# A change to a kernel

A Trainium2 kernel in raw Bass. Each change is traced through the code before it is run; then its result is given, and at the end why.

## The inputs

From the reference program:

~~~python
D_MODEL = 1024
BATCH = 1
SEQ = 512
DEPTH = 2
N_MIXERS = 2
NORM_EPS = 1e-6
MLA_HEADS = 8
MLA_Q_LORA = 384
MLA_KV_LORA = 256
MLA_NOPE = 128
MLA_ROPE = 64
MLA_V = 128
ROPE_THETA = 10000.0
ATTN_QBLOCK = 128
HG_HEADS = 8
HG_DK = D_MODEL // HG_HEADS
HG_DV = D_MODEL // HG_HEADS
HG_CHUNK = 64
PEER_HEADS = 8
PEER_NKEYS = 128
PEER_EXPERTS = PEER_NKEYS * PEER_NKEYS
PEER_QDIM = 256
PEER_HALF = PEER_QDIM // 2
PEER_TOPK = 16
PEER_TBLOCK = 128
kernel_name = 'hybrid_mla_hgrn2_peer'
_drawn_inputs = setup_inputs
def setup_inputs(seed: int = 0) -> dict:
    key = jax.random.key(seed)
    ks = jax.random.split(key, 20)
    n_a = (DEPTH + N_MIXERS - 1) // N_MIXERS
    n_b = DEPTH // N_MIXERS
    F = HG_HEADS * HG_DK
    E = HG_HEADS * HG_DV
    def nrm(k, shape, scale):
        return jax.random.normal(k, shape, jnp.float32) * scale
    def gain(k, shape):
        return 1.0 + 0.02 * jax.random.normal(k, shape, jnp.float32)
    return {
        'x': nrm(ks[0], (BATCH, SEQ, D_MODEL), 1.0),
        'positions': jnp.broadcast_to(jnp.arange(SEQ, dtype=jnp.int32), (BATCH, SEQ)),
        'ln_mix': gain(ks[1], (DEPTH, D_MODEL)),
        'ln_ffn': gain(ks[2], (DEPTH, D_MODEL)),
        'ln_final': gain(ks[3], (D_MODEL,)),
        'mla_w_in': nrm(ks[4], (n_a, D_MODEL, MLA_Q_LORA + MLA_KV_LORA + MLA_ROPE), D_MODEL ** -0.5),
        'mla_q_norm': gain(ks[5], (n_a, MLA_Q_LORA)),
        'mla_w_q_up': nrm(ks[6], (n_a, MLA_Q_LORA, MLA_HEADS * (MLA_NOPE + MLA_ROPE)), MLA_Q_LORA ** -0.5),
        'mla_kv_norm': gain(ks[7], (n_a, MLA_KV_LORA)),
        'mla_w_kv_up': nrm(ks[8], (n_a, MLA_KV_LORA, MLA_HEADS * (MLA_NOPE + MLA_V)), MLA_KV_LORA ** -0.5),
        'mla_w_out': nrm(ks[9], (n_a, MLA_HEADS * MLA_V, D_MODEL), (MLA_HEADS * MLA_V) ** -0.5),
        'hg_w_in': nrm(ks[10], (n_b, D_MODEL, 2 * F + 2 * E), D_MODEL ** -0.5),
        'hg_lb': nrm(ks[11], (DEPTH, F), 0.5),
        'hg_out_norm': gain(ks[12], (n_b, E)),
        'hg_w_out': nrm(ks[13], (n_b, E, D_MODEL), E ** -0.5),
        'peer_w_q': nrm(ks[14], (DEPTH, D_MODEL, PEER_HEADS * PEER_QDIM), D_MODEL ** -0.5),
        'peer_sub_keys': nrm(ks[15], (DEPTH, PEER_HEADS, 2, PEER_NKEYS, PEER_HALF), PEER_HALF ** -0.5),
        'peer_u': nrm(ks[16], (DEPTH, PEER_EXPERTS, D_MODEL), D_MODEL ** -0.5),
        'peer_v': nrm(ks[17], (DEPTH, PEER_EXPERTS, D_MODEL), (PEER_HEADS * PEER_TOPK) ** -0.5),
    }
def setup_inputs(seed=0):
    import zlib
    import numpy as np
    out = dict(_drawn_inputs(seed))
    spreads = {}
    factors = {'ln_mix': 3.158,
     'ln_ffn': 41.147,
     'ln_final': 9.027,
     'mla_q_norm': 8.0,
     'mla_kv_norm': 8.0,
     'hg_out_norm': 18.052}
    for name, (base, spread) in spreads.items():
        noise = np.random.default_rng([zlib.crc32(name.encode()), seed]).standard_normal(out[name].shape)
        drawn = base * np.exp(spread * noise) if base else spread * noise
        out[name] = __import__('jax').numpy.asarray(drawn.astype(out[name].dtype))
    for name, factor in factors.items():
        out[name] = (out[name] * factor).astype(out[name].dtype)
    return out
~~~

## The kernel

This version passes the check below. Parts that the changes do not touch are left out, as marked.

~~~python
from contextlib import ExitStack
import numpy as np
import concourse.bass as bass
from concourse import mybir
ALU = mybir.AluOpType
ACT = mybir.ActivationFunctionType
AX = mybir.AxisListType
F32 = mybir.dt.float32
F32R = mybir.dt.float32r
BF16 = mybir.dt.bfloat16
F16 = mybir.dt.float16
I32 = mybir.dt.int32
U32 = mybir.dt.uint32
P = 128
SEQ, DM = 512, 1024
TT = SEQ // P
KC = DM // P
HEADS = 8
EPS = 1e-6
Q_LORA, KV_LORA, NOPE, ROPE = 384, 256, 128, 64
QC, VC = Q_LORA // P, KV_LORA // P
Q_TILES = HEADS + HEADS * ROPE // P
PARTNER = [lane ^ 16 for lane in range(32)]
ATT_SCALE = float(NOPE + ROPE) ** -0.5
THETA = 10000.0
# ... lines 26 to 31 stand in the diff
SMALLEST_F = 2.0 ** -63
INV_2PI = 1.0 / (2.0 * np.pi)
ROUNDER = 12582912.0
TWO_PI = [6.28125, 0.0019350051879882812]
TWO_PI.append(2.0 * np.pi - TWO_PI[0] - TWO_PI[1])
PI_BELOW = 3.1415925
RING = 4
APART = 2
AFTER_VALUES = (TT - 1, *range(TT - 1))
GF = 4
GG = NKEYS // GF
DENSE_T = TT - 1
D = DENSE_T * P
FAR = TT - 1
QUADS = D // 4
HALF_QUADS = 8
HALF_TOK = 4 * HALF_QUADS
HALVES = QUADS // HALF_QUADS
ROWS = 6
EARLY_ROWS = 4
FIRST_GATHER = 12
FIRST_DVE_LOW = 36
ROUTES_AT = 38
FIRST_QUAD, END_QUAD = 41, 118
FAR_STEPS = NKEYS - 6
STREAM = [("z", 6), ("q_up", 5), ("k_up", 2), ("v_up", 2), ("mla_out", 8),
          ("pq0", 16), ("u0", NKEYS), ("v0", NKEYS),
          ("hg_q", 8), ("hg_f", 8), ("hg_i", 8), ("hg_g", 8), ("hg_out", 8),
          ("pq1", 16), ("u1", NKEYS), ("v1", NKEYS)]
BASE, N_TILES = {}, 0
for _name, _n in STREAM:
    BASE[_name] = N_TILES
    N_TILES += _n
C_ID, C_ONE, C_IOTA, C_CAUSAL, C_INV, C_SGN, C_COLS = 0, 128, 256, 384, 512, 513, 514
G_NAMES = [("mix0", KC), ("ffn0", KC), ("mix1", KC), ("ffn1", KC), ("q", QC), ("kv", VC), ("out", KC),
           ("lb0", KC), ("lb1", KC)]
G_AT, G_COLS = {}, 0
for _name, _n in G_NAMES:
    G_AT[_name] = G_COLS
    G_COLS += _n
ARENA = 26304
M_LEVEL, M_IOTA, M_PAIR, M_COLS = SEQ, SEQ + 8 * P, SEQ + 9 * P, SEQ + 9 * P + 2 * TOPK
GATE_UNIT = 4096.0
def quads_before(tile):
    return QUADS * min(max(tile - FIRST_QUAD, 0), END_QUAD - FIRST_QUAD) // (END_QUAD - FIRST_QUAD)
def dots_before(tile):
    first = FIRST_DVE_LOW - RING + 1
    return HK * min(max(tile - first, 0), NKEYS - first) // (NKEYS - first)
def dots_done_by(count):
    return next(t for t in range(NKEYS) if dots_before(t + 1) >= count)
def low_by_dve(n):
    return any(BASE[f"u{k}"] + FIRST_DVE_LOW <= n < BASE[f"v{k}"] + NKEYS for k in range(2))
def adds_before(step):
    return min(HK * step // FAR_STEPS, HK)
def lows_before(n):
    return sum(not low_by_dve(k) for k in range(n)), sum(low_by_dve(k) for k in range(n))
class Banks:
    def __init__(self):
        self.bank, self.before, self.ready, self.frees = {}, {}, {}, {}
        self.signals = 0
        self.count = {"act": 0, "dve": 0, "exp": 0, "state": 0, "kd": 0, "sum": 0, "spread": 0, "gate": 0}
        self.turn, self.last = {}, {}
    def add(self, key, frees, tile=None, banks=tuple(range(8))):
        n = self.turn.get(banks, 0)
        self.turn[banks] = n + 1
        bank = self.bank[key] = banks[n % len(banks)]
        self.before[key] = self.last.get(bank)
        self.last[bank] = key
        if tile is None:
            self.signals += 1
            self.ready[key] = ("ps_ready", self.signals)
        else:
            self.ready[key] = ("tile_used", tile + 1)
        self.count[frees] += 1
        self.frees[key] = (frees, self.count[frees])
SPREAD_AT = {(5, 6): 0, (6, 3): 1, (6, 6): 2, (7, 3): 3}
ROOTS = [(0, 4), (4, 7), (7, 8)]
def gate_parts(h, p):
    n = 8 * h + p
    return (2, 1, 2, 1, 1, 1, 0, 0)[(n - 4) % 8] if 4 <= n < 8 * HEADS - 4 else 0
def gate_finished(n):
    return n // 8 if n % 8 == 5 else None
def recurrence():
    part = 0
    while part < KC:
        yield "gate", 0, part
        part += 1
    for n in range(8 * HEADS + 2):
        h, p = divmod(n, 8)
        if n < 8 * HEADS:
            if p == 1:
                yield "kd", h, 0
            yield "a", h, p
            if p == 3:
                yield "st", h, 0
            if (h, p) in SPREAD_AT:
                yield "spread", SPREAD_AT[h, p], 0
            for k in range(gate_parts(h, p)):
                yield "gate", part // KC, part % KC
                part += 1
        if n >= 2 and (n - 2) % 8 == 7:
            yield "values", (n - 2) // 8, 0
            yield "ho", (n - 2) // 8, 0
        if n % 8 == 0 and n >= 16:
            yield "hss", n // 8 - 2, 0
    yield "spread", 4, 0
    yield "project", 0, 0
    yield "hss", HEADS - 1, 0
    yield "spread", 5, 0
    yield "spread", 6, 0
    yield "project", 2, 0
# ... lines 143 to 151 stand in the diff
    norm(0)
    for m in range(6):
        b.add(("z", m), "dve" if m == 5 else "act", BASE["z"] + m)
        if m in (3, 5):
            b.add(("zss", m // 5), "sum")
    for m in range(Q_TILES):
        end = 3 * m + 2
        last = end % 8 == 7 or m == Q_TILES - 1
        b.add(("q_up", m), "act" if m < HEADS else "dve", BASE["q_up"] + end // 8 if last else None)
    for m in range(8):
        end = 2 * m + 1
        b.add(("k_up", m), "act", BASE["k_up"] + end // 8 if end % 8 == 7 else None)
    eight("v_up", BASE["v_up"] + VC - 1, "act")
    for n in range(4 * HEADS + AHEAD + 1):
        if n < 4 * HEADS:
            b.add(("s", n), "exp", None, (0, 1, 2, 3))
        if AHEAD <= n < 4 * HEADS + AHEAD:
# ... lines 169 to 177 stand in the diff
            if n >= 1:
                b.add((f"sc{layer}", n - 1), "act")
        for n in range(2 * DENSE_T):
            b.add((f"v{layer}", n), "dve", BASE[f"v{layer}"] + NKEYS - 1 if n == 2 * DENSE_T - 1 else None,
                  (4, 5, 6, 7, 0, 1))
    peer(0)
    norm(2)
    for n in range(8):
        b.add(("hg_q", n), "act", BASE["hg_q"] + n)
    for n in range(8):
        b.add(("hg_f", n), "act", BASE["hg_f"] + n)
    eight("hg_i", BASE["hg_i"] + 7, "act", (2, 3, 6, 0, 1, 4, 5, 7))
    for what, h, p in recurrence():
        if what == "a":
            b.add(("a", h, p), "dve", None, (0, 1))
        elif what == "gate":
            if p == 0:
                b.add(("hg_g", h), "gate", BASE["hg_g"] + h, (6,))
        elif what not in ("values", "project"):
            b.add((what, h), *{"spread": ("spread", None, (4,)), "kd": ("kd", None, (4,)), "st": ("state", None, (5,)),
                               "ho": ("act", None, (7,)), "hss": ("sum", None, (5,))}[what])
    eight("hg_out", BASE["hg_out"] + 7, "dve", (0, 1, 2, 3, 6, 7, 5, 4))
    peer(1)
    return b
def model(nc, x, pos, consts, masks, gains, fgain, frows, mla_t, hg_t, pq_t, keys_t, u_t, u_rows, v_t, out):
    jobs = plan()
    ctx = ExitStack()
    with ctx:
        def sb(name, shape, dt=F32):
            return ctx.enter_context(nc.sbuf_tensor(name, shape, dt))
        sems = {}
        def sem(name):
            if name not in sems:
                sems[name] = ctx.enter_context(nc.semaphore(name))
            return sems[name]
        acts_dram = nc.dram_tensor("acts_dram", [NKEYS, P, D], F32, kind="Internal").ap()
        gates_dram = nc.dram_tensor("gates_dram", [GG, P, HALVES, GF, HALF_TOK], F32, kind="Internal").ap()
        PS = ctx.enter_context(nc.psum_tensor("PS", [P, 8, 512], F32))
        w_raw = sb("w_raw", [P, RING, 1024])
        w_hi = sb("w_hi", [P, RING, 1024], F32R)
        w_lo = sb("w_lo", [P, RING, 1024], F32R)
        x_hi = sb("x_hi", [P, KC, SEQ], F32R)
        x_lo = sb("x_lo", [P, KC, SEQ], F32R)
        resid = sb("resid", [P, TT, DM])
        const = sb("const", [P, C_COLS])
        mask_bits = sb("mask_bits", [P, M_COLS], mybir.dt.uint16)
        mask = mask_bits[:, :].bitcast(BF16)
        gain = sb("gain", [P, G_COLS])
        stat = sb("stat", [P, 16])
        arena = sb("arena", [P, ARENA])
        row_top, row_rec, row_bias, row_sum = (
            [stat[:, AHEAD * n + k:AHEAD * n + k + 1] for k in range(AHEAD)] for n in range(4))
        ident = const[:, C_ID:C_ID + P]
        ones = const[:, C_ONE:C_ONE + P]
        iota = const[:, C_IOTA:C_IOTA + P]
        causal = const[:, C_CAUSAL:C_CAUSAL + P]
        keep = mask[:, 0:SEQ]
        iota_pairs = mask[:, M_IOTA:M_PAIR].rearrange("p (e w) -> p e w", w=2)
        pair16 = mask[:, M_PAIR:M_COLS].rearrange("p (a w) -> p a w", w=2)
        level_mask = [mask[:, SEQ + P * n:SEQ + P * (n + 1)] for n in range(8)]
        def f32(ap):
            return ap.bitcast(F32)
        def cut(offset, *shape):
            n = int(np.prod(shape))
            ap = arena[:, offset:offset + n]
            if len(shape) == 1:
                return ap
            names = "abcd"[:len(shape)]
            return ap.rearrange(f"p ({' '.join(names)}) -> p {' '.join(names)}", **dict(zip(names, shape)))
        zT = cut(0, 5, SEQ)
        cosT, sinT = cut(3584, SEQ), cut(4096, SEQ)
        tmp = cut(4608, 4, SEQ)
        qn, kn = cut(6656, HEADS, SEQ), cut(10752, HEADS, SEQ)
        qr, kr = cut(14848, 4, SEQ), cut(16896, SEQ)
        vtok = cut(17408, TT, DM)
        pT = cut(21504, 2, TT, SEQ)
        prob = cut(0, AHEAD, SEQ)
        posi = tmp[:, 1, :].bitcast(I32)
        scaled = cut(22176, TT, DM)
        act_st = cut(0, RING, D)
# ... lines 258 to 317 left out
        def tile_order(k):
            return AFTER_VALUES if k in (2, 4) else tuple(range(TT))
# ... lines 320 to 328 left out
        def was_freed(eng, key):
            frees, count = jobs.frees[key]
            eng.wait_ge(freed[frees], count)
        def wait_low(eng, n):
            by_pool, by_dve = lows_before(n)
            if low_by_dve(n):
                eng.wait_ge(dve_low, by_dve + 1)
            else:
                eng.wait_ge(pool_low, by_pool + 1)
# ... lines 338 to 362 left out
        def _(sp):
# ... lines 364 to 367 left out
            def load_range(name, count, first=0):
                tiles = blocks[name]
                for k in range(first, first + count):
# ... lines 371 to 379 left out
            def experts(layer):
# ... lines 381 to 383 left out
                was_freed(sp, ("mla_out", 7) if layer == 0 else ("hg_out", 7))
# ... lines 385 to 436 left out
        def _(pool):
            def lows(first, end):
                for n in range(first, end):
# ... lines 440 to 442 left out
            def gather(layer, first, end):
                for k in range(first, end):
# ... lines 445 to 489 left out
        def _(act):
# ... lines 491 to 523 left out
            def norm(k, last_tile=None):
                rstd_of_resid(k)
                if k == 0:
                    for n in range(2):
                        high(n, n, 0)
                    act.wait_ge(sem("gain_in"), 16)
                else:
                    for n in range(last_tile - APART + 1, last_tile + 1):
                        next_high(n)
                for c in range(KC):
                    g = G_AT[["mix0", "ffn0", "mix1", "ffn1"][k]] + c
                    ready(act, ("xT", k, c))
                    act.activation(x_hi[:, c, :], PSb(("xT", k, c)), ACT.Copy,
                                   scale=gain[:, g:g + 1]).then_inc(sem("x_high"), 1)
# ... lines 538 to 540 left out
            norm(0)
# ... lines 542 to 613 left out
            for n in range(8 - APART):
                next_high(BASE["mla_out"] + n)
            def experts(layer):
# ... lines 617 to 620 left out
                norm(2 * layer + 1, bq - 1)
# ... lines 622 to 664 left out
                for s in range(2 * NKEYS):
# ... lines 666 to 672 left out
                    if s < 2 * NKEYS - APART:
# ... lines 674 to 684 left out
            norm(2, BASE["v0"] + NKEYS - 1)
# ... lines 686 to 710 left out
            def decay(h):
                act.wait_ge(sem("cumulated"), h + 1)
                if h >= 2:
                    was_freed(act, ("st", h - 2))
# ... lines 715 to 733 left out
            def roots(b):
                first, last = ROOTS[b]
                was_freed(act, ("hss", last - 1))
                act.activation(root_sq[:, first:last, :], mean_sq[:, first:last, :], ACT.Sqrt)\
# ... lines 738 to 752 left out
            was_freed(act, ("hg_i", 1))
# ... lines 754 to 792 left out
            for n in range(8 - APART):
# ... lines 794 to 797 left out
        def _(dve):
# ... lines 799 to 819 left out
            def norm(k, name=None, scale=scale_rows):
                for i in range(TT + 1):
                    if i == 1 and k in (2, 4):
                        scale(k, 0)
                    if i < TT and (i or k not in (2, 4)):
                        if name is not None:
                            add_to_resid(name, tile_order(k)[i])
                        if i >= 2 or i == 1 and k not in (2, 4):
                            scale(k, i - 1)
                        mean_square(k, i)
                    if i == TT:
                        scale(k, i - 1)
                if scale is not scale_rows:
                    return
                for c in range(KC):
                    g = G_AT[["mix0", "ffn0", "mix1", "ffn1"][k]] + c
                    dve.wait_ge(sem("x_high"), KC * k + c + 1)
                    free(dve.scalar_tensor_tensor(x_lo[:, c, :], PSb(("xT", k, c)), gain[:, g:g + 1],
                                                  f32(x_hi[:, c, :]), ALU.mult, ALU.subtract),
                         ("xT", k, c))
            def add_to_resid(name, t):
# ... lines 841 to 844 left out
                was_freed(dve, (name, 2 * t + 1))
                dve.sem_inc(sem("resid_done"), 1)
            dve.memset(stat[:, 12:13], 1.0).then_inc(sem("one_made"), 1)
            norm(0)
# ... lines 849 to 874 left out
            def square_of_latent(m):
                was_freed(dve, ("z", m))
                dve.tensor_tensor(qn[:, m, :], zT[:, m, :], zT[:, m, :], ALU.mult)\
                   .then_inc(sem("latent_sq"), 1)
            def latent_mean(n):
# ... lines 880 to 882 left out
                was_freed(dve, ("zss", n))
# ... lines 884 to 910 left out
            was_freed(dve, ("q_up", Q_TILES - 1))
            dve.sem_inc(sem("rotated"), 1)
            def row_max(n):
# ... lines 914 to 916 left out
                if n >= AHEAD:
                    was_freed(dve, ("s", n - AHEAD))
# ... lines 919 to 931 left out
            for n in range(4 * HEADS):
                w = (n % 4 + 1) * P
                was_freed(dve, ("s", n))
# ... lines 935 to 1000 left out
            def experts(layer):
                bu, bv = BASE[f"u{layer}"], BASE[f"v{layer}"]
                norm(2 * layer + 1, "mla_out" if layer == 0 else "hg_out")
                dve.wait_ge(sem("far_gain_in"), 16 * (layer + 1))
                dve.tensor_tensor(far_x, scaled[:, FAR, :], far_gain, ALU.mult).then_inc(sem("far_scaled"), 1)
                for n in range(16):
                    was_freed(dve, (f"sc{layer}", n))
# ... lines 1008 to 1118 left out
            norm(2, "v0")
            out_gain = gain[:, G_AT["out"]:G_AT["out"] + HEADS]
            chain(dve.tensor_scalar(out_gain, out_gain, 0.5, None, ALU.mult))
            for h in range(HEADS):
                was_freed(dve, ("hg_f", h))
# ... lines 1124 to 1148 left out
            def mask_level(n):
# ... lines 1150 to 1158 left out
                was_freed(dve, ("a", h, p - 1))
# ... lines 1160 to 1177 left out
            def gate_head(h):
                was_freed(dve, ("ho", h))
                was_freed(dve, ("hg_g", h))
# ... lines 1181 to 1191 left out
            def head_rstd(b):
                first, last = ROOTS[b]
                dve.wait_ge(sem("head_root"), b + 1)
                dve.reciprocal(rstd[:, first:last, :], root_sq[:, first:last, :]).then_inc(sem("head_rstd"), 1)
            def gated(h):
# ... lines 1197 to 1199 left out
                was_freed(dve, ("spread", h))
# ... lines 1201 to 1205 left out
            for n in range(8 * HEADS):
                h, k = divmod(n, 8)
                scale_level(n)
                if n >= 2:
                    mask_level(n - 2)
                if k == 3 and h >= 2:
                    head_mean(h - 2)
                if gate_finished(n) is not None:
                    gate_silu(gate_finished(n))
                if k == 6:
                    dve.wait_ge(sem("decay"), h + 1)
                    states(h)
                if k == 7:
                    if h >= 1:
                        gate_head(h - 1)
                    dve.wait_ge(sem("level_x"), (h + 1) * LEVELS)
                    dve.tensor_tensor(gq[:, h, :], gq[:, h, :], e_all[:, h % 2, :], ALU.mult)\
                       .then_inc(sem("q_decayed"), 1)
                if (h, k) == (5, 5):
                    head_rstd(0)
                if (h, k) in ((6, 1), (6, 6), (7, 1), (7, 6)):
                    gated({(6, 1): 0, (6, 6): 1, (7, 1): 2, (7, 6): 3}[h, k])
                if (h, k) in ((7, 1), (7, 3), (7, 5)):
                    gated_low(k // 2)
            mask_level(8 * HEADS - 2)
            mask_level(8 * HEADS - 1)
            gated_low(3)
            head_mean(6)
            head_rstd(1)
            gated(4)
            gate_head(7)
            head_mean(7)
            gated(5)
            gated_low(4)
            head_rstd(2)
            gated(6)
            gated_low(5)
            gated(7)
            gated_low(6)
            gated_low(7)
            experts(1)
            dve.wait_ge(sem("product_made"), 2 * NKEYS)
            dve.sem_inc(sem("final_free"), 1)
            def scale_final(k, i):
                t = tile_order(k)[i]
                if i == 0:
                    dve.wait_ge(sem("fgain_in"), 16)
                reciprocal_root(k, i)
                dve.scalar_tensor_tensor(final[:, t, :], resid[:, t, :], stat[:, t:t + 1], final_gain,
                                         ALU.mult, ALU.mult).then_inc(sem("final_made"), 1)
            norm(4, "v1", scale_final)
        @block.tensor
        def _(pe):
            def begin(key):
                if jobs.before[key] is not None:
                    was_freed(pe, jobs.before[key])
            def end(mm, key):
                return mm.then_inc(sem(jobs.ready[key][0]), 1)
            def three(ps, wh, wl, xh, xl, start, stop):
                pe.matmul(ps, wh, xh, start=start, stop=False)
                pe.matmul(ps, wh, xl, start=False, stop=False)
                return pe.matmul(ps, wl, xh, start=False, stop=stop)
            def across(ps, slot, normed=None, first=0, last=KC):
                cols = ps.shape[-1]
                for kc in range(first, last):
                    if normed is not None:
                        was_freed(pe, ("xT", normed, kc))
                    w = slice(kc * P, (kc + 1) * P)
                    mm = three(ps, w_hi[:, slot, w], w_lo[:, slot, w], x_hi[:, kc, 0:cols], x_lo[:, kc, 0:cols],
                               kc == 0, kc == KC - 1)
                return mm
            def projection(name, m, normed=None):
                n = BASE[name] + m
                wait_low(pe, n)
                begin((name, m))
                end(across(PSb((name, m)), n % RING, normed if m == 0 else None), (name, m))
            def half_row(name, kcs, x_at, kc, n):
                slot, xc = (BASE[name] + kc) % RING, x_at + kc
                t, w = slice(n // 2 * P, n // 2 * P + P), slice(n % 2 * 512, n % 2 * 512 + 512)
                if kc == 0:
# ... lines 1286 to 1297 stand in the diff
                        if t == 0:
                            wait_low(pe, BASE[name] + kc)
                            x_wait(kc)
                        for n in (2 * t, 2 * t + 1):
                            mm = half_row(name, kcs, x_at, kc, n)
                            if kc == kcs - 1:
                                end(mm, (name, n))
                        if t == TT - 1 and kc < kcs - 1:
                            mm.then_inc(tile_used, 1)
            def norm(k):
                for i, t in enumerate(tile_order(k)):
                    pe.wait_ge(sem("scaled"), TT * k + i + 1)
                    for c in range(KC):
                        if i == 0:
                            begin(("xT", k, c))
                        mm = pe.transpose(PSb(("xT", k, c))[:, t * P:(t + 1) * P],
                                          scaled[:, t, c * P:(c + 1) * P], ident)
                        if i == TT - 1:
                            end(mm, ("xT", k, c))
            pe.wait_ge(sem("ident_in"), 16)
            norm(0)
            pe.wait_ge(sem("const_in"), 16)
            def sum_of_squares(n, ms):
                begin(("zss", n))
                for m in ms:
                    pe.wait_ge(sem("latent_sq"), m + 1)
                    mm = pe.matmul(PSb(("zss", n)), ones, qn[:, m, :], start=m == ms[0], stop=m == ms[-1])
                end(mm, ("zss", n))
            for k in range(4):
                projection("z", k, 0)
            sum_of_squares(0, range(QC))
            projection("z", 4)
            wait_low(pe, BASE["z"] + 5)
            begin(("z", 5))
            for kc in range(KC):
                mm = across(PSb(("z", 5)), (BASE["z"] + 5) % RING, None, kc, kc + 1)
                if kc < QC + VC:
                    mm.then_inc(sem("latent_room"), 1)
            end(mm, ("z", 5))
            sum_of_squares(1, range(QC, QC + VC))
            def blocks_of(name, count, kcs, x_at):
                for m in range(count):
                    begin((name, m))
                    for kc in range(kcs):
                        b = kcs * m + kc
                        n = BASE[name] + b // 8
                        w = slice(b % 8 * P, b % 8 * P + P)
                        if name == "q_up" and m == 0:
                            pe.wait_ge(sem("latent_low"), kc + 1)
                        if b % 8 == 0:
                            wait_low(pe, n)
                        mm = three(PSb((name, m)), w_hi[:, n % RING, w], w_lo[:, n % RING, w],
                                   x_hi[:, x_at + kc, :], x_lo[:, x_at + kc, :], kc == 0, kc == kcs - 1)
                        if b % 8 == 7 and kc < kcs - 1:
                            mm.then_inc(tile_used, 1)
                    end(mm, (name, m))
            blocks_of("q_up", Q_TILES, QC, 0)
            pe.wait_ge(sem("latent_low"), QC + VC)
            blocks_of("k_up", 8, VC, QC)
# ... lines 1357 to 1362 stand in the diff
                    w, q, part = (qt + 1) * P, slice(qt * P, qt * P + P), slice(h % 2 * 64, h % 2 * 64 + 64)
                    begin(("s", n))
                    s = PSb(("s", n))[:, 0:w]
                    pe.matmul(s, qn[:, h, q], kn[:, h, 0:w], start=True, stop=False)
                    end(pe.matmul(s, qr[part, h // 2, q], kr[part, 0:w], start=False, stop=True), ("s", n))
# ... lines 1368 to 1373 stand in the diff
                        mm = pe.transpose(PSb(("pT", k))[:, j * P:(j + 1) * P],
                                          prob[:, k % AHEAD, j * P:(j + 1) * P], ident)
                    end(mm, ("pT", k))
                if n > AHEAD and (n - AHEAD) % 4 == 0:
                    h = (n - AHEAD) // 4 - 1
# ... lines 1379 to 1390 stand in the diff
                    pe.sem_inc(gates_made, 4)
                norm(2 * layer + 1)
                for n in range(17):
                    if n < 16:
                        key = (f"pq{layer}", n)
                        wait_low(pe, bq + n)
                        begin(key)
                        end(across(PSb(key), (bq + n) % RING, 2 * layer + 1 if n == 0 else None), key)
                    if n >= 1:
                        key = (f"sc{layer}", n - 1)
                        begin(key)
                        if n == 1:
                            pe.wait_ge(sem("keys_in"), 16 * (layer + 1))
                        was_freed(pe, (f"pq{layer}", n - 1))
                        for t in range(TT):
                            mm = pe.matmul(PSb(key)[:, t * P:(t + 1) * P], qT[:, (n - 1) % 2, t * P:(t + 1) * P],
                                           keysT[:, n - 1, :], start=True, stop=True)
                        end(mm, key)
                was_freed(pe, (f"sc{layer}", 15))
                def route_rows():
                    for n in range(3):
                        pe.wait_ge(*((sem("routed"), layer + 1) if n < 2 else (sem("gates"), layer + 1)))
                        for t in range(DENSE_T):
                            src = ids[:, n, t, :] if n < 2 else top[:, t].rearrange("p h k -> p (h k)")
                            mm = pe.transpose(PS[:, 4 + n, t * P:(t + 1) * P], src, ident)
                        mm.then_inc(sem("routeT_ps"), 1)
                def spread(q):
                    pe.wait_ge(sem("routeT"), layer + 1)
                    pe.wait_ge(onehots, QUADS // 2 * layer + q // 2 + 1)
                    pe.wait_ge(gate_moved, QUADS * layer + q + 1)
                    o = q // 2 % 2
                    for k in range(4):
                        for w in range(2):
                            mm = pe.matmul(PS[:, 4 + q % 4, k * P:(k + 1) * P], onehot1[:, o, q % 2 * 4 + k],
                                           onehot2[:, o, w, q % 2 * 4 + k], start=w == 0, stop=w == 1)
                    mm.then_inc(gates_made, 1)
                for c in range(NKEYS):
                    if c == ROUTES_AT:
                        route_rows()
                    for q in range(quads_before(c), quads_before(c + 1)):
                        spread(q)
                    wait_low(pe, bu + c)
                    pe.wait_ge(gelu_done, NKEYS * layer + c + 1)
                    across(PS[:, c % 4, 0:D], (bu + c) % RING).then_inc(tile_used, 1)
                pe.wait_ge(gate_moved, QUADS * (layer + 1) + 4)
                def value_rows(c, n):
                    xh, xl = product_at(x_hi, c), product_at(x_lo, c)
                    key, w = (f"v{layer}", n), slice(n % 2 * 512, n % 2 * 512 + 512)
                    mm = three(PSb(key), xh[:, n // 2], xl[:, n // 2], w_hi[:, (bv + c) % RING, w],
                               w_lo[:, (bv + c) % RING, w], c == 0, c == NKEYS - 1)
                    return end(mm, key) if c == NKEYS - 1 else mm
                for c in range(NKEYS - APART):
                    wait_low(pe, bv + c)
                    pe.wait_ge(sem("product_low"), NKEYS * layer + c + 1)
                    for n in range(2 * DENSE_T):
                        if c == 0 and n == 4:
                            pe.wait_ge(gelu_done, NKEYS * (layer + 1) + 2)
                        mm = value_rows(c, n)
                    mm.then_inc(tile_used, 1)
                for t in range(DENSE_T):
                    for c in range(NKEYS - APART, NKEYS):
                        if t == 0:
                            wait_low(pe, bv + c)
                            pe.wait_ge(sem("product_low"), NKEYS * layer + c + 1)
                        for n in (2 * t, 2 * t + 1):
                            mm = value_rows(c, n)
                        if t == DENSE_T - 1 and c < NKEYS - 1:
                            mm.then_inc(tile_used, 1)
                pe.wait_ge(gelu_done, NKEYS * (layer + 1) + 4)
            experts(0)
            norm(2)
            for name in ("hg_q", "hg_f"):
                for m in range(8):
                    projection(name, m, 2 if name == "hg_q" else None)
            token_major("hg_i", 8, 0, lambda kc: None, APART)
            def upper(ap, p):
                return ap.rearrange("p (b s m) -> p b s m", s=2, m=P >> p)[:, :, 1]
            for what, h, p in recurrence():
                if what == "kd":
                    begin(("kd", h))
# ... lines 1471 to 1490 left out
                elif what == "st":
                    begin(("st", h))
                    if h == 0:
                        was_freed(pe, ("hg_i", 7))
                    was_freed(pe, ("kd", h))
# ... lines 1496 to 1525 left out
                elif what == "project":
                    for kc in (h, h + 1):
                        wait_low(pe, BASE["hg_out"] + kc)
                        pe.wait_ge(sem("gated_low"), kc + 1)
                        for n in range(4):
                            half_row("hg_out", 8, 0, kc, n)
                elif what == "values":
                    begin(("ho", h))
                    was_freed(pe, ("a", h, LEVELS))
# ... lines 1535 to 1539 left out
                else:
                    was_freed(pe, ("st", h))
# ... lines 1542 to 1547 left out
            for kc in range(4):
                for n in range(4, 8):
                    mm = half_row("hg_out", 8, 0, kc, n)
                mm.then_inc(tile_used, 1)
            token_major("hg_out", 8, 0, lambda kc: pe.wait_ge(sem("gated_low"), kc + 1), APART, 4)
# ... lines 1553 to 1626 left out
~~~

## The check

Each version is built for the chip and then run in the instruction-level simulator with its race detector on. The run must end, and the outputs must be finite and agree with the reference within bounds. A version can fail by a data race, a semaphore race, a deadlock, NaN or inf, wrong values, a read of memory that it has not written, or a refusal by the build. The simulator fills memory that was never written with NaN and refuses most reads of bytes that still belong to an earlier tile. The race detector takes semaphore waits and drains, with what follows from them, as order. Queue order serves between TensorE's matmuls and transposes, except in the row-tile case below; on another engine it does not order a compute instruction's write after an earlier compute instruction's read, whatever the distance. It also counts as data races, when nothing orders them, two engines on one PSUM bank and 32-partition quadrant, reads included; two matmuls from different row tiles of one tiling mode into one bank and quadrant; and two Pool instructions in which different Q7 cores both read or both write the same 16 partitions, the cores being counted from each operand's start partition. A wait on an engine's compute instruction covers its earlier compute instructions. Most reads of SBUF or PSUM bytes last written under another tensor's name are refused, padding included.

## Change 1, to the kernel above

~~~diff
--- before.py
+++ after.py
@@ -26,6 +26,7 @@
 NKEYS, TOPK = 128, 16
 HK = HEADS * TOPK
 AHEAD = 3
+OUT_EARLY = [(0, 0), (0, 1), (1, 0), (1, 1), (0, 2), (0, 3)]
 LEVELS = 7
 STAIRS = 8 * TOPK + 8
 LOWEST = -3.0e38
@@ -143,9 +144,9 @@
     yield "spread", 7, 0
 def plan():
     b = Banks()
-    def norm(k):
+    def norm(k, banks=tuple(range(8))):
         for c in range(KC):
-            b.add(("xT", k, c), "dve")
+            b.add(("xT", k, c), "dve", None, banks)
     def eight(name, last_tile, frees, banks=tuple(range(8))):
         for n in range(8):
             b.add((name, n), frees, last_tile if n == 7 else None, banks)
@@ -169,9 +170,10 @@
             b.add(("pT", n - AHEAD), "act", None, (4, 5))
         if n > AHEAD and (n - AHEAD) % 4 == 0:
             b.add(("o", (n - AHEAD) // 4 - 1), "dve", None, (6, 7))
-    eight("mla_out", BASE["mla_out"] + 7, "dve")
+    after_heads = (0, 1, 2, 3, 4, 6, 5, 7)
+    eight("mla_out", BASE["mla_out"] + 7, "dve", after_heads)
     def peer(layer):
-        norm(2 * layer + 1)
+        norm(2 * layer + 1, tuple(range(8)) if layer else after_heads)
         for n in range(17):
             if n < 16:
                 b.add((f"pq{layer}", n), "act", BASE[f"pq{layer}"] + n)
@@ -1286,12 +1288,13 @@
                     begin((name, n))
                 return three(PSb((name, n)), x_hi[:, xc, t], x_lo[:, xc, t], w_hi[:, slot, w],
                              w_lo[:, slot, w], kc == 0, kc == kcs - 1)
-            def token_major(name, kcs, x_at, x_wait, apart=1, first=0):
+            def token_major(name, kcs, x_at, x_wait, apart=1, first=0, early=()):
                 for kc in range(first, kcs - apart):
                     wait_low(pe, BASE[name] + kc)
                     x_wait(kc)
                     for n in range(8):
-                        mm = half_row(name, kcs, x_at, kc, n)
+                        if (kc, n) not in early:
+                            mm = half_row(name, kcs, x_at, kc, n)
                     mm.then_inc(tile_used, 1)
                 for t in range(TT):
                     for kc in range(kcs - apart, kcs):
@@ -1357,6 +1360,11 @@
             token_major("v_up", VC, QC, lambda kc: None)
             pe.wait_ge(sem("rotated"), 1)
             was_freed(pe, ("k_up", 7))
+            def out_rows(parts):
+                for kc, n in parts:
+                    wait_low(pe, BASE["mla_out"] + kc)
+                    was_freed(pe, ("o", kc))
+                    half_row("mla_out", 8, 0, kc, n)
             for n in range(4 * HEADS + AHEAD + 1):
                 if n < 4 * HEADS:
                     h, qt = n // 4, n % 4
@@ -1368,6 +1376,8 @@
                 if AHEAD <= n < 4 * HEADS + AHEAD:
                     k = n - AHEAD
                     h, qt = k // 4, k % 4
+                    if k == 4 * HEADS - 1:
+                        out_rows([(kc, n) for kc in range(2) for n in range(2)])
                     pe.wait_ge(sem("prob"), k + 1)
                     begin(("pT", k))
                     for j in range(qt + 1):
@@ -1379,12 +1389,14 @@
                     begin(("o", h))
                     if h == 0:
                         was_freed(pe, ("v_up", 7))
+                    if h == HEADS - 1:
+                        out_rows([(0, 2), (0, 3)])
                     was_freed(pe, ("pT", 4 * h + 3))
                     for j in range(TT):
                         mm = pe.matmul(PSb(("o", h))[:, j * P:SEQ], vtok[:, j, h * P:(h + 1) * P],
                                        pT[:, h % 2, j, j * P:SEQ], start=j == 0, stop=j == TT - 1)
                     end(mm, ("o", h))
-            token_major("mla_out", 8, 0, lambda kc: was_freed(pe, ("o", kc)), APART)
+            token_major("mla_out", 8, 0, lambda kc: was_freed(pe, ("o", kc)), APART, 0, OUT_EARLY)
             def experts(layer):
                 bu, bv, bq = BASE[f"u{layer}"], BASE[f"v{layer}"], BASE[f"pq{layer}"]
                 if layer == 0:
~~~

### Trace

1. Hunks in order.
   - `OUT_EARLY` lists six (kc, n) pairs.
   - `plan.norm` takes a `banks` tuple.
   - `mla_out` and layer 0's `norm(1)` use `after_heads = (0,1,2,3,4,6,5,7)`, which changes PSUM banks and `before` links.
   - `token_major` gains `early` and skips those `half_row` calls.
   - `out_rows` is new: `wait_low`, `was_freed` on `o`, `half_row`.
   - It is called at k = 31 with (0,0), (0,1), (1,0), (1,1), and at h = 7 with (0,2), (0,3).
   - The `mla_out` call passes `0, OUT_EARLY`.

2. Bank plan before `mla_out`. `s` cycles over banks 0-3, so s28, s29, s30 and s31 are last on 0, 1, 2 and 3. `pT` alternates 4, 5, so pT30 is last on 4 and pT31 on 5. `o` alternates 6, 7, so o6 is last on 6 and o7 on 7. The tuple `after_heads` is a new key of `turn`, so it starts at zero. `mla_out` 0..7 gets banks 0,1,2,3,4,6,5,7 with `before` = s28, s29, s30, s31, pT30, o6, pT31, o7. Every link names the true last user.

3. Does the removal from the `range(8)` turn shift later banks? Earlier entries are 8 (xT) + 6 + 2 (z, zss) + 12 (q_up) + 8 (k_up) + 8 (v_up) = 44. Formerly `mla_out` and xT1 took 16 more, giving 60. Both 44 and 60 are 4 modulo 8, so `("pq0", 0)` stays on bank 4 and everything after it keeps its bank. The hard-coded `PS[:, c % 4, ...]` and `PS[:, 4 + q % 4, ...]` therefore meet the same neighbours. xT1 runs turns 8-15 of the new tuple, so xT(1,c) sits on `mla_out` c's bank, with `before` = `("mla_out", c)`. The next users are pq0,0 on bank 4 after xT(1,4), pq0,1 on bank 5 after xT(1,6), and sc0,0 on bank 6 after xT(1,5). All are DVE frees that depend on PE transposes already issued.

4. Do the counts change? `add` is called in the same order with the same `frees` and `tile`, so `signals` and the `dve` counts are as before. The early rows call only `half_row`, never `end`, so `ps_ready` does not move out of turn. `mla_out` n still ends at kc = 7 in order of n.

5. Could a reader need `mla_out` 2t and 2t+1 on adjacent banks, now that t = 2 has (4,6) and t = 3 has (5,7)? The body of `add_to_resid` is left out. The same function serves `hg_out`, whose banks are `(0, 1, 2, 3, 6, 7, 5, 4)`; its last pair, (5,4), descends. A read of two ascending banks from the first would take banks 5 and 6 there. The printed data points to per-key access, so this closes on the `hg_out` tuple rather than on the unseen body.

6. First early trip, n = 34, k = 31. All scores were issued by n = 31. For (0,0), `wait_low(pe, BASE["mla_out"])` concerns tile 6+5+2+2 = 15, slot 3. `was_freed(pe, ("o", 0))` concerns o0, issued at n = 7. Then `begin` waits for the exponential of s28. For (1,0) the waits are tile 16, slot 0, and o1, issued at n = 11. None of these conditions needs pT31 or o7, so the PSUM and attention waits form no cycle.

7. Are the weights for tiles 15 and 16 prepared before ACT ends the attention? ACT's loop after the heads is `next_high(BASE["mla_out"] + n)` for n = 0..5. `norm(0)` calls `high(0,...)` and `high(1,...)`, and `norm(1, bq - 1)` calls `next_high` for the last `APART` = 2 tiles, 21 and 22. This fits `next_high(n)` preparing tile n + 2. On that reading the post-attention loop would make 17 to 22, and `norm(1)` 23 and 24. Tiles 15 and 16 would then belong to the calls for v_up tiles 13 and 14, which precede that loop in stream order.

8. The exact place of those two calls is left out, as are Pool's and SP's waits. On the ring, tile 15 shares slot 3 with tile 11, and tile 16 shares slot 0 with tile 12. Both old tiles are k_up's, whose uses PE issues before attention. `low_by_dve` covers only u and v tiles, so both lows are Pool's. No printed line ties them to the end of the heads, and the early list uses exactly kc 0 and 1. A deadlock remains possible only through unseen placement.

9. Are the activations complete? `out_rows` makes the same wait as the old call, `was_freed(pe, ("o", kc))`. The DVE free for o1 counts past o0's. Slots kc = 0 and 1 of `x_hi` and `x_lo` are then final, while later heads write slots of other kc. `half_row` reads `x_at + kc` with `x_at` = 0. No read meets unwritten bytes.

10. PSUM overlap on banks 0-3. (0,0) and (0,1) start only after the s28 and s29 exponentials. (1,0) and (1,1) follow them in PE order and accumulate. (0,2) and (0,3) run at n = 35 and `begin` on s30 and s31. Could DVE still read s28 through `row_max`? Passing trips reuse a score bank after the same `exp` free alone (s4 after s0), and the exponential needs the row bias from that maximum. Meanwhile the pT transposes use 4, 5 and the o matmuls use 6, 7, which are other banks.

11. Accumulation flags. The Trainium skill's PSUM page states that a first matmul clears bits over its whole 2 KiB bank and the quadrants it writes. (0,0) starts in bank 0, (0,1) in 1, (0,2) in 2 and (0,3) in 3, with one open group per bank. pT31, which runs between (1,1) and (0,2), and o7, which runs after (0,3), clear banks 5 and 7 only. Bank 0 receives kc = 0, 1, 2..5, then 6, 7. Each product occurs once: `if (kc, n) not in early` drops exactly the six issued.

12. Row tiles. s28-s31 are head 7, so `part` is 64..128, a half-row tile into banks 0-3. The full-array early rows follow an exponential that waited for those matmuls, so the two never overlap.

13. `token_major` trips. kc = 0 issues n = 4..7, with `begin` on pT30, o6, pT31 and o7. kc = 1 issues n = 2..7. In both, `mm` is the n = 7 matmul, which carries one `tile_used` increment. The Trainium skill's TensorE page says matmuls complete in program order, so this increment covers the early reads of slots 3 and 0. kc = 2..5 are unchanged. Reuse of these slots still waits for `tile_used`.

14. At n = 35, `out_rows([(0, 2), (0, 3)])` stands between `begin(("o", 7))` and the wait for pT31. ACT's work on pT31 depends on its `end`, already issued at n = 34. No cycle arises. The comprehension variables stay local, and `hg_out`'s call still passes `APART, 4` with `early` empty.

15. Forecast: a pass. The riskiest new access is the early write of banks 0-3 with tiles 15 and 16. The banks close on `begin`'s s28-s31 waits and the inputs on `was_freed(pe, ("o", kc))`. Weight readiness rests on the `next_high` offset of step 7. The residual risk is a deadlock from unseen ACT or Pool placement.

Verdict before the run: it passes the check (chance of passing: 88 in 100).

### Result

The version passed the check.

## Why change 1 passed

A near version deadlocked:

~~~text
DeadlockException: Deadlock detected!
simulate(): machine quiescent with 32 timeline(s) still parked — deadlock:
  core 0 I-103: parked on SemWait { wait: SyncWait { sync_type: semaphore, id: 111, ant_name: Some("pool_low"), wait_mode: sem_ge_imm, wait_value: Some(20), wait_reg: None }, receive_overhead_ns: 0 }
  core 0 I-10736: parked on SemWait { wait: SyncWait { sync_type: semaphore, id: 178, ant_name: Some("o_high"), wait_mode: sem_ge_imm, wait_value: Some(8), wait_reg: None }, receive_overhead_ns: 7 }
[cut]
~~~

From that version to this one:

~~~diff
--- before.py
+++ after.py
@@ -27,5 +27,5 @@
 HK = HEADS * TOPK
 AHEAD = 3
-OUT_EARLY = [(kc, n) for kc in range(3) for n in range(2)]
+OUT_EARLY = [(0, 0), (0, 1), (1, 0), (1, 1), (0, 2), (0, 3)]
 LEVELS = 7
 STAIRS = 8 * TOPK + 8
@@ -145,7 +145,7 @@
 def plan():
     b = Banks()
-    def norm(k):
+    def norm(k, banks=tuple(range(8))):
         for c in range(KC):
-            b.add(("xT", k, c), "dve")
+            b.add(("xT", k, c), "dve", None, banks)
     def eight(name, last_tile, frees, banks=tuple(range(8))):
         for n in range(8):
@@ -171,7 +171,8 @@
         if n > AHEAD and (n - AHEAD) % 4 == 0:
             b.add(("o", (n - AHEAD) // 4 - 1), "dve", None, (6, 7))
-    eight("mla_out", BASE["mla_out"] + 7, "dve")
+    after_heads = (0, 1, 2, 3, 4, 6, 5, 7)
+    eight("mla_out", BASE["mla_out"] + 7, "dve", after_heads)
     def peer(layer):
-        norm(2 * layer + 1)
+        norm(2 * layer + 1, tuple(range(8)) if layer else after_heads)
         for n in range(17):
             if n < 16:
@@ -1360,10 +1361,9 @@
             pe.wait_ge(sem("rotated"), 1)
             was_freed(pe, ("k_up", 7))
-            def out_rows(kcs):
-                for kc in kcs:
+            def out_rows(parts):
+                for kc, n in parts:
                     wait_low(pe, BASE["mla_out"] + kc)
                     was_freed(pe, ("o", kc))
-                    for n in range(2):
-                        half_row("mla_out", 8, 0, kc, n)
+                    half_row("mla_out", 8, 0, kc, n)
             for n in range(4 * HEADS + AHEAD + 1):
                 if n < 4 * HEADS:
@@ -1378,5 +1378,5 @@
                     h, qt = k // 4, k % 4
                     if k == 4 * HEADS - 1:
-                        out_rows(range(2))
+                        out_rows([(kc, n) for kc in range(2) for n in range(2)])
                     pe.wait_ge(sem("prob"), k + 1)
                     begin(("pT", k))
@@ -1391,5 +1391,5 @@
                         was_freed(pe, ("v_up", 7))
                     if h == HEADS - 1:
-                        out_rows(range(2, 3))
+                        out_rows([(0, 2), (0, 3)])
                     was_freed(pe, ("pT", 4 * h + 3))
                     for j in range(TT):
~~~

The riskiest point is the early `half_row` at k = 31. It runs before PE has issued the pT31 transposes, and `begin` waits for the bank's previous user. The rule is the code's own: PE may not wait for the release of work it issues later. `eight("mla_out", BASE["mla_out"] + 7, "dve", after_heads)` puts rows 0-3 on banks 0-3 behind s28-s31, which `exp` frees without pT31 or o7.

The near version drew from the common turn. After 44 entries, 44 mod 8 = 4, so row 0 took bank 4 (before = pT30) and row 1 bank 5 (before = pT31). Its `out_rows(range(2))` reached (0, 1) and `begin` waited for ACT to free pT31, whose transposes stood later on the same queue. PE stops, pT31 and o7 are never made, and the printed wait for `o_high` at 8 stays parked. The PE entry is cut, so that pair is likely by the message but forced by the code.

The `pool_low` wait for 20, tile 19, is likely downstream: that tile shares slot 3 with tile 15, still in use. Whether `out_rows(range(2, 3))` would also have stalled is not run.

On a chip. No chip run of this version is shown, and a pass in the simulator leaves that open.

The trace in hindsight. The forecast was right. Step 2, with step 6, decided it: rows 0-3 wait on s28-s31, and "None of these conditions needs pT31 or o7". The recounted banks, 44 and 60 turns, tile 15 and 16 slots and trips n = 34 and 35 all hold.

Step 7's offset, "`next_high(n)` preparing tile n + 2", is a guess. The near run's wait for 20 suggests a lead of four, if its waiter passed the lower counts in order; no printed line settles it. Steps 5, 7, 8 and 10 lean on left-out bodies. The pass settles, for the simulator, the doubt about tiles 15 and 16 and the per-key reading of `mla_out`.

To carry over. When matmuls are moved ahead of other work on the same engine, list each moved tile's bank and its previous user. Check that the user's release needs nothing issued later on that engine.
